# A change to a kernel

A Trainium2 kernel in raw Bass. Each change is traced through the code before it is run; then its result is given, and at the end why.

## The inputs

From the reference program:

~~~python
D_MODEL = 1024
BATCH = 1
SEQ = 2048
DEPTH = 1
CTX_LEN = 256
GRID_W = 64
EXPAND = 2
MIX_WIDTH = EXPAND * D_MODEL
HGRN_WIDTH = MIX_WIDTH // 2
FOURIER_WIDTH = MIX_WIDTH - HGRN_WIDTH
HGRN_HEAD_DIM = 128
HGRN_HEADS = HGRN_WIDTH // HGRN_HEAD_DIM
FOURIER_GROUPS = 4
FOURIER_GROUP_DIM = FOURIER_WIDTH // FOURIER_GROUPS
IN_WIDTH = 5 * HGRN_WIDTH + 2 * FOURIER_WIDTH
CHUNK = 32
POS_BASE = 10000.0
EPS = 1e-6
F_MIN = 1e-6
kernel_name = "hybrid_hgrn2_fnet_prefix"
F32 = jnp.float32
_drawn_inputs = setup_inputs
def setup_inputs(seed: int = 0) -> dict:
    key = jax.random.key(seed)
    ks = jax.random.split(key, 14)
    d = D_MODEL
    nrm = lambda k, s: jax.random.normal(k, s, dtype=F32)
    return {
        "x": nrm(ks[0], (BATCH, SEQ, d)),
        "c": nrm(ks[1], (BATCH, d)),
        "ctx": nrm(ks[2], (BATCH, CTX_LEN, d)),
        "c_ctx": nrm(ks[3], (d,)),
        "norm_w": 1.0 + 0.02 * nrm(ks[4], (DEPTH, d)),
        "w_ada": 0.5 * d ** -0.5 * nrm(ks[5], (DEPTH, d, 3 * d)),
        "b_ada": 0.01 * nrm(ks[6], (DEPTH, 3 * d)),
        "w_in": d ** -0.5 * nrm(ks[7], (DEPTH, d, IN_WIDTH)),
        "lower_bounds": 1.0 + 0.1 * nrm(ks[8], (2, DEPTH, HGRN_WIDTH)),
        "hgrn_norm_w": 1.0 + 0.02 * nrm(ks[9], (DEPTH, HGRN_WIDTH)),
        "w_fourier": FOURIER_GROUP_DIM ** -0.5 * nrm(ks[10], (DEPTH, FOURIER_GROUPS, FOURIER_GROUP_DIM, FOURIER_GROUP_DIM)),
        "b_fourier": 0.01 * nrm(ks[11], (DEPTH, FOURIER_WIDTH)),
        "w_out": MIX_WIDTH ** -0.5 * nrm(ks[12], (DEPTH, MIX_WIDTH, d)),
        "final_norm_w": 1.0 + 0.02 * nrm(ks[13], (d,)),
    }
def setup_inputs(seed=0):
    import zlib
    import numpy as np
    out = dict(_drawn_inputs(seed))
    spreads = {}
    factors = {'ctx': 51.148,
     'c_ctx': 64.0,
     'norm_w': 8.0,
     'b_ada': 8.0,
     'hgrn_norm_w': 27.864,
     'b_fourier': 51.017,
     'final_norm_w': 7.815}
    for name, (base, spread) in spreads.items():
        noise = np.random.default_rng([zlib.crc32(name.encode()), seed]).standard_normal(out[name].shape)
        drawn = base * np.exp(spread * noise) if base else spread * noise
        out[name] = __import__('jax').numpy.asarray(drawn.astype(out[name].dtype))
    for name, factor in factors.items():
        out[name] = (out[name] * factor).astype(out[name].dtype)
    return out
~~~

## The kernel

This version passes the check below. Parts that the changes do not touch are left out, as marked.

~~~python
from contextlib import ExitStack
from dataclasses import dataclass
import concourse.bass as bass
import numpy as np
from concourse import mybir
from concourse.alu_op_type import AluOpType as ALU
F32 = mybir.dt.float32
F32R = mybir.dt.float32r
U8 = mybir.dt.uint8
ACT = mybir.ActivationFunctionType
AX = mybir.AxisListType
P = 128
D = 1024
SEQ = 2048
# ... lines 15 to 17 left out
HEADS = 8
HG = HEADS * P
FG = 4
FC = 256
FW = FG * FC
MIX = HG + FW
NT = SEQ // P
GRP = 512
# ... lines 26 to 30 left out
DMA = 16
# ... lines 32 to 41 left out
def wait_count(engine, sem, n):
    if n > 0:
        engine.wait_ge(sem, n)
def row_on_all(ap_1d, n):
    return ap_1d.rearrange("(o n) -> o n", o=1).to_broadcast([P, n])
class Room:
    def __init__(self, nc, stage):
        self.nc, self.stage, self.stack, self.sems = nc, stage, ExitStack(), []
# ... lines 50 to 53 left out
    def clear(self, pool, but=()):
# ... lines 55 to 58 left out
    def sb(self, name, shape, dt=F32):
        return self.stack.enter_context(self.nc.sbuf_tensor(f"{self.stage}_{name}", shape, dt))
    def at(self, name, shape, offset, dt=F32):
        return self.nc.alloc_sbuf_tensor_at(f"{self.stage}_{name}", shape, dt, offset=offset)
# ... lines 63 to 65 left out
    def ps(self, name, shape=(P, GRP), dt=F32):
        return self.stack.enter_context(self.nc.psum_tensor(f"{self.stage}_{name}", list(shape), dt))
    def sem(self, name):
        s = self.stack.enter_context(self.nc.semaphore(f"{self.stage}_{name}"))
        self.sems.append(s)
        return s
PIECES = {
# ... lines 73 to 81 left out
H_GROUP = KT * GRP * 4
N_BLOCKS = HG // W
KB = 1024
WORK = 78 * KB
HALF_LINE = 64
@dataclass
class Handover:
# ... lines 89 to 99 left out
    mid_here: object
    wave_fills: int
    first_fills: int
    all_fills: int
    keys_stored: int
# ... lines 105 to 111 stand in the diff
    HC = KT * CTX * 4
    VALUE_BLOCK = (0, 1, 5, 14)
# ... lines 114 to 118 left out
    EVEN_N, ODD_N = (HALF + 2) // EVENS, HALF // ODDS
# ... lines 120 to 165 left out
    here = [r.at(f"here{i}", [P, GRP], spare + 2 * KB * i) for i in range(2)]
    both = [r.at(f"both{i}", [P, GRP], spare + (4 + 2 * i) * KB) for i in range(2)]
    there = r.at("there", [P, GRP + 1], spare + 8 * KB)
    mid_out = r.at("mid_out", [2 * FG, EVEN_N], spare + 10304)
    mid_rows = r.at("mid_rows", [FG, HALF + 2], spare)
    mid_low_rows = r.at("mid_low_rows", [FG, HALF + 2], spare + 4160)
    mid_half = r.at("mid_half", [FG, QUART + 1], spare + 8320)
    mid_st = r.at("mid_st", [MID_K, HALF], spare + 4160, F32R)
# ... lines 174 to 179 stand in the diff
    stage2 = [r.at(f"stage2{b}", [P, D], h_base + (NG + 3) * H_GROUP + 4096 * b) for b in range(4)]
    stage_c = [r.at(f"stage_c{b}", [P, D], hc_base + HC + 4096 * b) for b in range(CT)]
    row0 = [r.at(f"row0{b}", [P, H], h_base + 2048 * b) for b in range(4)]
# ... lines 183 to 191 left out
    stat = r.at("stat", [P, TILES, 3], little + 800)
    ps_row = [bank[1][i * P // 4:(i + 1) * P // 4, :] for i in range(4)]
# ... lines 194 to 199 stand in the diff
    ps_mid = bank[4][0:2 * FG, 0:EVEN_N]
    cond_in, small_in, masks_in_sem, col_in = (r.sem(n) for n in ("cond_in", "small_in", "masks_in", "col_in"))
    w_mod_in = [r.sem(f"w_mod_in{i}") for i in range(8)]
# ... lines 203 to 208 stand in the diff
     inv_done, normed, turned, modulated, split_hi, split_done) = (r.sem(n) for n in (
         "cleared", "ident_done", "consts_set", "silu_done", "exp_done", "lb_done", "row_done", "rows_copied", "vec_done", "vec_added", "mod_ready", "coded",
# ... lines 211 to 241 left out
    @block.gpsimd
    def _(pool):
        pool.memset(ident[:], 0.0).then_inc(cleared, 1)
# ... lines 245 to 250 stand in the diff
            pool.wait_ge(paired, i + 1)
            pool.dma_start(tokens[0][k * P:(k + 1) * P, at:at + GRP], both[i % 2][:]).then_inc(pair_stored[i % 2], DMA)
            pool.dma_start(tokens[1][k * P:(k + 1) * P, at:at + GRP], here[i % 2][:]).then_inc(pair_stored[i % 2], DMA)
        for i in range(2):
            pool.wait_ge(pair_stored[i], PAIRS * DMA)
        pool.wait_ge(mid_stored, EVENS * DMA)
        pool.dma_start(mid_rows[:], waves_mid[0:FG, :]).then_inc(mid_here, DMA)
        pool.dma_start(mid_low_rows[:], waves_mid[FG:2 * FG, :]).then_inc(mid_here, DMA)
        pool.wait_ge(mid_here, 2 * DMA)
# ... lines 260 to 274 left out
    def _(sp):
# ... lines 276 to 296 left out
        def load_tokens(s):
# ... lines 298 to 303 left out
            sp.dma_start(slot(s)[1][:, 0:n], tokens[odd][k * P:(k + 1) * P, at:at + n]).then_inc(token_here[s % 4], DMA)
# ... lines 305 to 314 left out
        for k in range(KT // 2, KT):
# ... lines 316 to 321 stand in the diff
        for t in range(8, 12):
# ... lines 323 to 362 left out
    def _(v):
# ... lines 364 to 414 left out
        def pair_tokens(i):
# ... lines 416 to 429 stand in the diff
            v.wait_ge(w_raw_here[k % 4], (k // 4 + 1) * DMA)
# ... lines 431 to 435 left out
            left, right = w_raw[k % 4][:, :, 1:P], w_raw[k % 4][:, :, 2 * P - 1:P:-1]
# ... lines 437 to 439 left out
            nc.vector.tensor_tensor(w_fold[k][:, :, 1:P], left, right, ALU.add).then_inc(w_folded, 1)
# ... lines 441 to 569 left out
    def _(act):
# ... lines 571 to 577 left out
            act.wait_ge(sq_done, t + 1)
            nc.scalar.activation(stat[:, t, 1:2], stat[:, t, 0:1], ACT.Sqrt, scale=1.0 / D, bias=eps[:, 0:1]).then_inc(root_done, 1)
# ... lines 580 to 585 stand in the diff
        def modulate_rows(g):
            for k in range(KT):
# ... lines 588 to 590 left out
                nc.scalar.activation(tmp[e % TMP][:], bank[4 + e % 4][:], ACT.Identity, scale=mod_mul[:, k, 0:1],
# ... lines 592 to 680 left out
        for half in range(P // GRID_W):
            act.dma_start(col[half * GRID_W:(half + 1) * GRID_W, :], col_code).then_inc(col_in, DMA)
        act.dma_start(masks[:], masks_in).then_inc(masks_in_sem, DMA)
# ... lines 684 to 693 left out
        modulate_rows(0)
        for t in range(4, 8):
# ... lines 696 to 701 stand in the diff
        for f in range(2, 4):
            evacuate_rows(0, f)
        copy_gate()
        modulate_rows(2)
        for t in range(12, TILES):
# ... lines 707 to 712 stand in the diff
            evacuate_rows(0, f)
        evacuate_context_value(0)
# ... lines 715 to 774 left out
    @block.tensor
    def _(pe):
        def turn_rows(g, first=0, end=KT):
            for k in range(first, end):
                e = g * KT + k
# ... lines 780 to 785 stand in the diff
                        pe.wait_ge(normed, t + 1)
                    last = nc.tensor.transpose(bank[4 + e % 4][:, u * P:(u + 1) * P], xs[t][:, k * P:(k + 1) * P], ident[:])
                last.then_inc(turned, 1)
        def turn_context():
            pe.wait_ge(normed, TILES)
            for f in range(KT // 2):
                pe.wait_ge(modulated, T_FILLS + f - 3)
                for half in range(2):
# ... lines 794 to 846 left out
        def context_state(h):
# ... lines 848 to 851 left out
            for d in range(2):
                for t in range(CT):
# ... lines 854 to 859 stand in the diff
            for k in range(KT):
# ... lines 861 to 878 left out
        def wave_step(s):
# ... lines 880 to 886 left out
            for group in range(FG):
# ... lines 888 to 893 left out
                done = mm3(nc, wave_bank(n_fill)[:, 0:size], w_high[k][:, group, :], w_low[k][:, group, :], high[:, 0:size], low[:, 0:size],
# ... lines 895 to 897 left out
            if not odd:
# ... lines 899 to 902 left out
                done = nc.tensor.matmul(ps_mid[0:FG, :], w_mid[:, k, 0:FG], low[:, 0:size], start=False, stop=k == KT - 1)
# ... lines 904 to 926 left out
        for g in range(1, NG):
# ... lines 928 to 933 stand in the diff
        value_fill(0, KT)
# ... lines 935 to 987 left out
LEVELS = (BASE, 16, 32, 64)
MASKED = 3
def score_masks():
    s, t = np.arange(P)[:, None], np.arange(P)[None, :]
    masks = np.zeros((P, 2, MASKED, P), np.uint8)
# ... lines 993 to 1015 left out
def heads(nc, block, r, front_room, work, spare, bank, handed, w_in, one_minus_lb, ident, masks, h_hi, h_lo, states, value_rows, scratch, o_rows):
    PROD, OPS, GATED, CHAIN, TOT = 8, 6, 7, 5, 5
    KEYS_T, INC, OUT = 6, 7, 8
    BANK_OF = (1, 2, 2, 2)
    PARTS = [slice(at, at + 32) for at in range(0, P, 32)]
# ... lines 1021 to 1030 left out
    HC, VALUES, QUERY_W, RAW, GATE_W, OUT_ROWS, LITTLE = (work + i * KB for i in (60, 44, 28, 0, 8, 24, 76))
# ... lines 1032 to 1114 left out
        at = 2 * GRP // BASE - 2 * GRP // b
# ... lines 1116 to 1122 left out
    def outputs(pe, h, g):
        n, b = NG * h + g, g % 2
        for d in range(2):
            wait_count(pe, copied[d], MASKED * n + MASKED)
            wait_count(pe, chained[d], CHAIN * n + TPG)
            for t in range(TPG):
# ... lines 1129 to 1131 left out
                done = nc.tensor.matmul(ps[d][2][:, t, :], tile(query_far[d], t), state[d][:, before, :], start=g < NG // 2, stop=True)
# ... lines 1133 to 1238 left out
    def _(pe):
# ... lines 1240 to 1275 left out
        def step(h, g, last):
# ... lines 1277 to 1307 left out
            for t in range(TPG):
                for side in range(2):
                    for d in range(2):
                        done = nc.tensor.matmul(ps[d][2][PARTS[2 * d + side], t, (1 - d) * 64:(2 - d) * 64], joint_key(d)[:, 2 * t + d, side, :],
# ... lines 1312 to 1316 left out
            for d in range(2):
# ... lines 1318 to 1320 left out
                for t in range(TPG):
                    done = nc.tensor.transpose(ps[d][0][:, t, :], tile(key_far[d], t), ident[:])
                done.then_inc(product[d], 1)
            project_half(h, g, 8)
            for d in range(2):
                wait_count(pe, key_t_copied[d], n + 1)
                wait_count(pe, copied[d], MASKED * n + 2)
                for t in range(TPG):
                    done = nc.tensor.matmul(ps[d][1][:, t, :], key_t[d][:, t, :], value[d][b][:, t, :], start=True, stop=True)
# ... lines 1330 to 1581 left out
HALF, QUART = SEQ // 2, SEQ // 4
TAIL_ROOM = 207 * KB + 256
SPARE = 12 * KB
MID_AT = 32
MID_K = 2 * MID_AT + FG
QT = QUART // P
def wave_tables():
# ... lines 1589 to 1597 left out
    ang = 2 * np.pi * (c[:, None] * c[None, :P] % FC) / FC
    chan = np.stack([np.cos(ang), np.sin(ang)]) / np.sqrt(SEQ * FC)
    last = np.zeros((FG, FC, FG))
    last[np.arange(FG), :, np.arange(FG)] = (-1.0) ** c / np.sqrt(SEQ * FC)
    by_row = lambda m: m.reshape(len(m), FC // P, P, -1).transpose(2, 0, 1, 3).reshape(P, -1)
    sign = (-1.0) ** np.arange(QUART)
    return (tab.reshape(-1, P, QUART).transpose(1, 0, 2).astype(np.float32),
# ... lines 1605 to 1611 stand in the diff
    F_FIRST = 6
    FOLD, SMALL_W, TAB = 0, 64 * KB + HALF_LINE, 80 * KB + 2 * HALF_LINE
    PARTS, ROWS, LITTLE = 144 * KB + 2 * HALF_LINE, 176 * KB + 3 * HALF_LINE, 204 * KB + 3 * HALF_LINE
    TAB_PLACE = (0, 2, 1, 3)
    def at(name, shape, offset, dt=F32):
        return r.at(name, shape, base + offset, dt)
# ... lines 1618 to 1622 left out
    u = [[at(f"u{i}{b}", [P, HALF + 1], FOLD + (2 * b + i) * u_slot) for b in range(2)] for i in range(2)]
    halves = [at(f"halves{i}", [P, QUART + 1], FOLD + 4 * u_slot + 2112 * i) for i in range(2)]
    fold_hi, fold_lo = (at(n, [P, SEQ], FOLD + HALF_LINE + 33280 + 8 * KB * i, F32R) for i, n in enumerate(("fold_hi", "fold_lo")))
# ... lines 1626 to 1637 stand in the diff
    sine = at("sine", [P, 2, QUART], ROWS)
    y = at("y", [P, SEQ], ROWS + 4 * KB)
    g = [at(f"g{c}", [P, SEQ], ROWS + (12 + 8 * c) * KB) for c in range(CC)]
    raw_sign_row, sign_row = at("raw_sign_row", [1, 2], LITTLE + 2 * KB + 288), at("sign_row", [1, 2], LITTLE + 2 * KB + 320, F32R)
    mid_hi, mid_lo = (at(n, [1, FC], LITTLE + i * KB, F32R) for i, n in enumerate(("mid_hi", "mid_lo")))
    sign_cols = at("sign_cols", [P, QT, 2], LITTLE + 2 * KB, F32R)
    raw_sign = at("raw_sign", [P, QT, 2], LITTLE + 2 * KB + 32)
    mid_in = at("mid_in", [P, 1], LITTLE + 2 * KB + 352)
    mid_col = at("mid_col", [FG, 1], LITTLE + 2 * KB + 384)
# ... lines 1647 to 1660 left out
    res_gate, fnw, work, tmp = (at(n, [P, D], ROWS + (8 + 4 * i) * KB) for i, n in enumerate(("res_gate", "fnw", "work", "tmp")))
    row, col = (at(n, [P, H], ROWS + (24 + 2 * i) * KB) for i, n in enumerate(("row", "col")))
    hn = at("hn", [P, HEADS], LITTLE + 2 * KB + 96)
    eps = at("eps", [P, 1], LITTLE + 2 * KB + 128)
# ... lines 1665 to 1688 stand in the diff
    w_hi_done, w_lo_done = sems("w_hi_done", "w_lo_done")
    f_here = [r.sem(f"f_here{i}") for i in range(3)]
    f_hi_done, f_lo_done, f_used = sems("f_hi_done", "f_lo_done", "f_used")
    o_here, x_here, out_stored = ([r.sem(f"{n}{b}") for b in range(2)] for n in ("o_here", "x_here", "out_stored"))
    rows_here, hn_here, eps_set = sems("rows_here", "hn_here", "eps_set")
    summed, squared, reduced, rooted, inverted, scaled, gated, turned, a_hi_done, a_lo_done, a_used = sems(
        "summed", "squared", "reduced", "rooted", "inverted", "scaled", "gated", "turned", "a_hi_done", "a_lo_done", "a_used")
    coded, products_used, residual, row_squared, row_rooted, row_inverted, finished = sems(
# ... lines 1697 to 1723 left out
    def _(pool):
# ... lines 1725 to 1727 left out
        def load_w(k):
            pool.dma_start(w_raw[k][:], w_view[k]).then_inc(w_here[k], DMA)
# ... lines 1730 to 1743 left out
        r.clear(pool, but=LATE)
        heads_room.clear(pool, but=LATE)
    @block.sync
    def _(sp):
        def pieces_stored(n):
            heads_done = 2 * n + 2
            for sem in left.proj_stored:
                sp.wait_ge(sem, min(left.units_of_head * heads_done, left.all_units) // 2 * DMA)
        def load_u(n):
# ... lines 1753 to 1760 stand in the diff
        def store_y(n, c):
            at = n * FC + c * P
            sp.wait_ge(y_gated, 2 * n + c + 1)
            sp.dma_start(y_f[at:at + P, :], g[c][:]).then_inc(stored[c], DMA)
        def load_table(a):
            sp.dma_start(tab_raw[a][:], tables_in[:, TABLE_AT[a]:TABLE_AT[a] + TIMES[a]]).then_inc(table_here[a], DMA)
# ... lines 1767 to 1771 left out
        def load_o(t):
            tok, b = slice(t * P, (t + 1) * P), t % 2
            for d in range(2):
                sp.dma_start(o[d][b][:], o_rows[d][tok, :]).then_inc(o_here[b], DMA)
            sp.dma_start(ga[b][:], gate_a[:, tok].rearrange("(h p) t -> p h t", p=P)).then_inc(o_here[b], DMA)
        def load_x(t):
            tok, b = slice(t * P, (t + 1) * P), t % 2
            sp.dma_start(x[b][:], x_rows[tok, :]).then_inc(x_here[b], DMA)
# ... lines 1780 to 1787 stand in the diff
            part = middle[i // 2 * FG:(i // 2 + 1) * FG, :]
            sp.dma_start(mid_st[i * MID_AT:i * MID_AT + FG, :].bitcast(F32), part).then_inc(mid_here, DMA)
        sp.dma_start(mid_col[:], middle_col).then_inc(mid_here, DMA)
# ... lines 1791 to 1796 stand in the diff
            sp.dma_start(dst[:], src).then_inc(small_here, DMA)
        load_table(3)
        pieces_stored(0)
        for c in range(CC):
            load_g(0, c)
        load_u(1)
        for n in range(FG):
            if n < FG - 1:
# ... lines 1805 to 1812 stand in the diff
                    sp.wait_ge(stored[c], (FG - 1) * DMA)
                load_f(0)
                load_f(1)
            for c in range(CC):
# ... lines 1817 to 1822 left out
        for d in range(2):
            sp.wait_ge(left.o_stored[d], left.steps * DMA)
# ... lines 1825 to 1834 left out
        for half in range(P // GRID_W):
# ... lines 1836 to 1853 left out
    def _(v):
        def fold_again(n, a):
            src, op = u[a // 2][n % 2], (ALU.add, ALU.subtract, ALU.subtract, ALU.add)[a]
            out = array(fold, a)
            if a == 0:
                v.wait_ge(u_here[n % 2], (n // 2 + 1) * 2 * DMA)
                half = halves[0][:, 0:QUART + 1]
# ... lines 1861 to 1868 left out
            if a == 2:
                half = halves[1][:, 0:QUART + 1]
# ... lines 1871 to 1881 left out
        def split_fold_low(n, a):
            v.wait_ge(fold_hi_done, 4 * n + a + 1)
            nc.vector.tensor_tensor(array(fold_lo, a), array(fold, a), array(fold_hi, a).bitcast(F32), ALU.subtract).then_inc(fold_lo_done, 1)
        def split_table_low(i):
            a = A_ORDER[i]
            v.wait_ge(table_hi_done, i + 1)
            nc.vector.tensor_tensor(tab_lo[a][:], tab_raw[a][:], tab_hi[a][:].bitcast(F32), ALU.subtract).then_inc(table_lo_done, 1)
# ... lines 1889 to 1900 stand in the diff
            nc.vector.tensor_tensor(p_lo[a][:, t:t + 2, :], ps_p[f % 4], p_hi[a][:, t:t + 2, :].bitcast(F32),
                                    ALU.subtract).then_inc(p_lo_done, 1)
# ... lines 1903 to 2078 left out
    def _(act):
        def split_fold_high(n, a):
            act.wait_ge(fold_done, 5 * n + (a + 1 if a < 3 else 5))
            wait_count(act, p_done, 8 * n)
            nc.scalar.activation(array(fold_hi, a), array(fold, a), ACT.Copy).then_inc(fold_hi_done, 1)
        def split_table_high(i):
            a = A_ORDER[i]
# ... lines 2086 to 2102 stand in the diff
            nc.scalar.activation(p_hi[a][:, t:t + 2, :], ps_p[f % 4], ACT.Copy).then_inc(p_hi_done, 1)
        def copy_sine(n, c, odd):
# ... lines 2105 to 2107 left out
            nc.scalar.activation(sine[:, odd, :], ps_y[2 + odd][:], ACT.Copy).then_inc(sine_copied, 1)
        def copy_top(n, c):
# ... lines 2110 to 2112 left out
            nc.scalar.activation(y[:, HALF:HALF + 1], ps_top[:, 0:1], ACT.Copy).then_inc(top_copied, 1)
# ... lines 2114 to 2143 left out
        act.wait_ge(left.proj_done, left.all_units)
# ... lines 2145 to 2152 left out
        act.wait_ge(small_here, len(small) * DMA)
        nc.scalar.activation(sign_cols[:], raw_sign[:], ACT.Copy).then_inc(signs_ready, 1)
        nc.scalar.activation(sign_row[:], raw_sign_row[:], ACT.Copy).then_inc(signs_ready, 1)
        for n in range(FG):
# ... lines 2157 to 2163 stand in the diff
            for f in range(8):
                if n == 0 and f == 2:
                    for sem in left.proj_stored:
                        act.wait_ge(sem, left.all_units // 2 * DMA)
                if n == 0 and f == 4:
                    for d in range(2):
                        act.wait_ge(left.o_stored[d], left.steps * DMA)
# ... lines 2171 to 2226 left out
                root(t + 2)
        for b in range(2):
# ... lines 2229 to 2258 stand in the diff
            for f in range(8):
                a = f // 2
                if f % 2 == 0:
                    pe.wait_ge(fold_lo_done, 4 * n + a + 1)
                wait_count(pe, p_lo_done, 8 * n + max(f - 3, 0))
                if f == 3:
                    pe.wait_ge(mid_lo_done, n + 1)
                for t in range(2):
                    tile = f % 2 * 2 + t
                    at = slice(a * QUART + tile * P, a * QUART + (tile + 1) * P)
                    done = mm3(nc, ps_p[f % 4][:, t, :], fold_hi[:, at], fold_lo[:, at],
                               cw_hi[:, a // 2, :], cw_lo[:, a // 2, :], True, a >= 2)
                    if a < 2:
                        at = slice((1 - a) * QUART + tile * P, (1 - a) * QUART + (tile + 1) * P)
                        done = nc.tensor.matmul(ps_p[f % 4][:, t, :], mid_st[:, at], mid_w[:], start=False, stop=True)
                done.then_inc(p_done, 1)
        def waves(n, c):
# ... lines 2276 to 2280 left out
            for a in A_ORDER:
# ... lines 2282 to 2286 left out
                if a % 2:
                    for t in range(QT):
                        done = mm3(nc, ps_y[a][:], p_hi[a][:, t, ch], p_lo[a][:, t, ch], tab_hi[a][:, t, :], tab_lo[a][:, t, :],
                                   t == 0, t == QT - 1)
                else:
                    for i, out in enumerate((slice(0, EIGHTH), slice(EIGHTH, QUART))):
                        for t in range(QT // 2):
                            at = i * QT // 2 + t
                            done = mm3(nc, ps_y[a][:, out], p_hi[a][:, at, ch], p_lo[a][:, at, ch], tab_hi[a][:, t, out], tab_lo[a][:, t, out],
                                       t == 0, t == QT // 2 - 1 and (a, i) != (0, 0))
                        if a == i == 0:
                            nc.tensor.matmul(ps_y[0][:, out], mid_hi[0:1, ch], signs, start=False, stop=False)
                            done = nc.tensor.matmul(ps_y[0][:, out], mid_lo[0:1, ch], signs, start=False, stop=True)
# ... lines 2300 to 2322 left out
        def a_part(t, half):
# ... lines 2324 to 2332 left out
            if half:
                last.then_inc(a_used, 1)
        def turn_heads(t):
            pe.wait_ge(scaled, t + 1)
            wait_count(pe, gated, t)
            for k in range(KT):
                last = nc.tensor.transpose(ps_t[k // 4][:, k % 4, :], o[0][t % 2][:, k * P:(k + 1) * P], ident[:])
# ... lines 2340 to 2347 stand in the diff
            if n == 0:
                pe.wait_ge(left.proj_copied, left.all_units)
            channels(n)
            if n == 0:
                for d in range(2):
                    pe.wait_ge(left.o_copied[d], left.steps)
# ... lines 2354 to 2361 stand in the diff
        f_part(1, 0, F_FIRST)
# ... lines 2363 to 2377 left out
def program(nc, x, ctx, w_ada, b_ada, w_in, w_fourier, w_out, final_norm_w, conds, b_ada_cols, norm_w_cols, bounds_cols,
            hgrn_cols, b_fourier_cols, row_codes, col_code, masks_in, tables, chan_tables, sign_cols, sign_row, out):
# ... lines 2380 to 2385 stand in the diff
    tokens = [scratch(f"token_{name}", (D, HALF)) for name in ("sums", "differences")]
    waves_even, waves_odd, waves_mid = scratch("waves_even", (FG * P, HALF + 2)), scratch("waves_odd", (FG * P, HALF)), scratch("waves_mid", (2 * FG, HALF + 2))
    o_rows = [scratch(f"head_out{d}", (SEQ, HG)) for d in range(2)]
    pieces = {name: scratch(f"piece_{name}", (HG, SEQ)) for name in PIECES}
    y_f = scratch("fourier_out", (FW, SEQ))
    with Room(nc, "all") as r, Room(nc, "head") as heads_room:
        ident = r.sb("ident", [P, P])
        r.sb("lead", [P, HALF_LINE], U8)
# ... lines 2394 to 2400 stand in the diff
            masks = s.at("masks", [P, 2, MASKED, P], work + WORK, U8)
            one_minus_lb = s.at("one_minus_lb", [P, 2, HEADS], work + WORK + 2 * MASKED * P)
            h_hi = [s.at(f"h_hi{g}", [P, KT, GRP], base + g * H_GROUP, F32R) for g in range(NG)]
            h_lo = [s.at(f"h_lo{g}", [P, KT, GRP], base + (NG + g) * H_GROUP, F32R) for g in range(NG)]
        with nc.Block() as block:
            with Room(nc, "front") as front_room:
# ... lines 2407 to 2423 stand in the diff
def position_codes():
# ... lines 2425 to 2431 left out
def kernel(**inputs):
# ... lines 2433 to 2436 left out
    tables, chan_tables, sign_cols, sign_row = wave_tables()
# ... lines 2438 to 2456 left out
~~~

## The check

Each version is built for the chip and then run in the instruction-level simulator with its race detector on. The run must end, and the outputs must be finite and agree with the reference within bounds. A version can fail by a data race, a semaphore race, a deadlock, NaN or inf, wrong values, a read of memory that it has not written, or a refusal by the build. The simulator fills memory that was never written with NaN and refuses most reads of bytes that still belong to an earlier tile. The race detector takes semaphore waits and drains, with what follows from them, as order. Queue order serves between TensorE's matmuls and transposes, except in the row-tile case below; on another engine it does not order a compute instruction's write after an earlier compute instruction's read, whatever the distance. It also counts as data races, when nothing orders them, two engines on one PSUM bank and 32-partition quadrant, reads included; two matmuls from different row tiles of one tiling mode into one bank and quadrant; and two Pool instructions in which different Q7 cores both read or both write the same 16 partitions, the cores being counted from each operand's start partition. A wait on an engine's compute instruction covers its earlier compute instructions. Most reads of SBUF or PSUM bytes last written under another tensor's name are refused, padding included.

## Change 1, to the kernel above

~~~diff
--- before.py
+++ after.py
@@ -105,7 +105,8 @@
     queries_stored: int
     all_stored: int
 def front(nc, block, r, work, spare, bank, x_rows, ctx_rows, w_ada, w_in, conds, b_ada, b_ada_cols, norm_w_cols, bounds_cols, row_codes, col_code, masks_in,
-          ident, masks, one_minus_lb, h_base, h_hi, h_lo, states, value_rows, tokens, waves_even, waves_odd, waves_mid, middle, middle_col, pair_stored, mid_here, pieces, gate_row):
+          ident, masks, one_minus_lb, h_base, h_hi, h_lo, states, value_rows, tokens, waves_even, waves_odd, waves_mid, middle, middle_col, pair_stored, mid_here, pieces, gate_row,
+          chan_in, w_fourier, wave_w, wave_w_mid, wave_w_out):
     H = D // 2
     CT = CTX // P
     NB = N_BLOCKS
@@ -174,6 +175,13 @@
     w_gate = [r.at(f"w_gate{k}", [P, D], h_base + (2 + k // 4 * NG) * H_GROUP + k % 4 * 4 * KB) for k in range(KT)]
     gate_bias = r.at("gate_bias", [1, D], work)
     gate_part = r.at("gate_part", [P, W], little + KB)
+    CC = FC // P
+    chan_all = r.at("chan", [P, 2 * CC * P + FG * CC * FG], spare)
+    chan = chan_all[:, 0:2 * CC * P].rearrange("p (i k c) -> p i k c", i=2, k=CC)
+    chan_mid = chan_all[:, 2 * CC * P:].rearrange("p (n k c) -> p n k c", n=FG, k=CC)
+    w_four = r.at("w_four", [P, FG, CC, FC], spare + 2176)
+    wave_w_st = [r.at(f"wave_w_st{i}", [P, 2 * FC], work + (56 + 2 * i) * KB) for i in range(2)]
+    wave_w_mid_st = [r.at(f"wave_w_mid_st{i}", [FG, 2 * FC], spare + 2176 + 4 * KB * i) for i in range(2)]
     silu_wide = r.at("silu_wide", [P, KT, P // 4], little + KB)
     w_mod = [r.at(f"w_mod{k}", [P, 2 * D], h_base + at * H_GROUP + k % 2 * 8 * KB) for k, at in enumerate((1, 1, NG + 1, NG + 1, 2, 2, NG + 2, NG + 2))]
     stage1 = [r.at(f"stage1{b}", [P, D], h_base + 3 * H_GROUP + 4096 * b) for b in range(4)]
@@ -194,6 +202,7 @@
     ps_turned = bank[0][:].rearrange("p (c n) -> p c n", n=P)
     ps_vec = bank[0][:].rearrange("p (c i s) -> p i c s", c=TPG, i=TPG)[:, :, :, 0:2]
     ps_gate = [bank[7][i * P // 4:(i + 1) * P // 4, 0:W] for i in range(TPG)]
+    ps_wave_w, ps_wave_w_mid = bank[6:8], bank[5]
     ps_z = bank[4][:].rearrange("p (d t) -> p d t", d=2)
     ps_kt = bank[6][:].rearrange("p (d t k) -> p d t k", d=2, t=CT)
     ps_s = bank[7][:, 0:2 * P].rearrange("p (d e) -> p d e", d=2)
@@ -203,6 +212,8 @@
     x_in = [r.sem(f"x_in{t}") for t in range(TILES)]
     w_here, gate_bias_in, gate_out = (r.sem(n) for n in ("w_here", "gate_bias_in", "gate_out"))
     w_gate_in = [r.sem(f"w_gate_in{k}") for k in range(KT)]
+    chan_here, w_four_here, wave_w_done, wave_w_copied, wave_w_mid_copied = (r.sem(n) for n in (
+        "chan_here", "w_four_here", "wave_w_done", "wave_w_copied", "wave_w_mid_copied"))
     stored = [r.sem(f"stored{i}") for i in range(2)]
     s_out = r.sem("s_out")
     (cleared, ident_done, consts_set, silu_done, exp_done, lb_done, row_done, rows_copied, vec_done, vec_added, mod_ready, coded, sq_done, root_done,
@@ -245,6 +256,14 @@
         pool.wait_ge(cleared, 1)
         pool.affine_select(out=ident[:], in_=ident[:], compare_op=ALU.not_equal, fill=1.0, base=0,
                            pattern=[[-1, P]], channel_multiplier=1).then_inc(ident_done, 1)
+        for i in range(2):
+            for n in (2 * i, 2 * i + 1):
+                pool.wait_ge(wave_w_copied, n + 1)
+                pool.dma_start(wave_w[n * P:(n + 1) * P, :], wave_w_st[n % 2][:]).then_inc(wave_w_out, DMA)
+            pool.wait_ge(wave_w_mid_copied, i + 1)
+            for n in (2 * i, 2 * i + 1):
+                pool.dma_start(wave_w_mid[n * FG:(n + 1) * FG, :], wave_w_mid_st[i][:, n % 2 * FC:(n % 2 + 1) * FC]).then_inc(wave_w_out, DMA)
+        pool.wait_ge(wave_w_out, 2 * FG * DMA)
         pool.memset(there[:, GRP:GRP + 1], 0.0).then_inc(row_set, 1)
         for i in range(PAIRS):
             at, k = i // KT * GRP, i % KT
@@ -316,6 +335,8 @@
             load_mod(k)
         for t in range(4, 8):
             load_x(t)
+        sp.dma_start(chan_all[:], chan_in).then_inc(chan_here, DMA)
+        sp.dma_start(w_four[:].rearrange("p n c d -> p (n c) d"), w_fourier.rearrange("(c p) d -> p c d", p=P)).then_inc(w_four_here, DMA)
         sp.wait_ge(row_done, 1)
         for k in range(KT):
             sp.dma_start(w_gate[k][:], w_ada[0][k * P:(k + 1) * P, 2 * D:3 * D]).then_inc(w_gate_in[k], DMA)
@@ -416,14 +437,14 @@
             b, g, k = i % 2, i // KT, i % KT
             wait_count(v, pair_stored[b], i // 2 * 2 * DMA)
             wait_count(v, paired, i)
+            if i == 0:
+                v.wait_ge(row_set, 1)
             nc.vector.tensor_tensor(here[b][:], h_hi[g][:, k, :].bitcast(F32), h_lo[g][:, k, :].bitcast(F32), ALU.add)
             if g:
                 nc.vector.tensor_tensor(there[:, GRP:GRP + 1], h_hi[3][:, k, 0:1].bitcast(F32), h_lo[3][:, k, 0:1].bitcast(F32), ALU.add)
             nc.vector.tensor_tensor(there[:, 0:GRP], h_hi[3 - g][:, k, :].bitcast(F32), h_lo[3 - g][:, k, :].bitcast(F32),
                                     ALU.add).then_inc(summed, 1)
             v.wait_ge(summed, i + 1)
-            if i == 0:
-                v.wait_ge(row_set, 1)
             nc.vector.tensor_tensor(both[b][:], here[b][:], there[:, GRP:0:-1], ALU.add)
             nc.vector.tensor_tensor(here[b][:], here[b][:], there[:, GRP:0:-1], ALU.subtract).then_inc(paired, 1)
         def fold_wave_weights(k):
@@ -580,6 +601,13 @@
         def copy_rows():
             act.wait_ge(row_done, 1)
             nc.scalar.activation(rows_sc[:], bank[1][:], ACT.Copy).then_inc(rows_copied, 1)
+        def copy_wave_weights(i):
+            for n in (2 * i, 2 * i + 1):
+                act.wait_ge(wave_w_done, n + 1)
+                if i:
+                    act.wait_ge(wave_w_out, 4 * DMA)
+                nc.scalar.activation(wave_w_st[n % 2][:], ps_wave_w[n % 2][:], ACT.Copy).then_inc(wave_w_copied, 1)
+            nc.scalar.activation(wave_w_mid_st[i][:], ps_wave_w_mid[0:FG, :], ACT.Copy).then_inc(wave_w_mid_copied, 1)
         def copy_gate():
             act.wait_ge(gate_row_done, 1)
             nc.scalar.activation(gate_part[:], bank[7][:, 0:W], ACT.Copy).then_inc(gate_copied, 1)
@@ -696,6 +724,7 @@
             root(t)
         for f in range(2):
             evacuate_rows(0, f)
+        copy_wave_weights(0)
         modulate_rows(1)
         for t in range(8, 12):
             root(t)
@@ -707,6 +736,7 @@
             root(t)
         for f in range(4, 6):
             evacuate_rows(0, f)
+        copy_wave_weights(1)
         modulate_rows(3)
         modulate_context()
         for f in range(6, 8):
@@ -780,6 +810,10 @@
                 wait_count(pe, modulated, e - 3)
                 if (g, k) == (2, 3):
                     pe.wait_ge(gate_copied, 1)
+                if g % 2 and k == 1:
+                    pe.wait_ge(wave_w_mid_copied, g // 2 + 1)
+                if g % 2 and k in (2, 3):
+                    pe.wait_ge(wave_w_copied, g - 2 + k)
                 for u in range(TPG):
                     t = g * TPG + u
                     if k == 0:
@@ -854,6 +888,19 @@
                     last = nc.tensor.matmul(ps_s[:, d, :], key_t[:, d, t, :], v_ctx[:, t, h * P:(h + 1) * P],
                                             start=t == 0, stop=t == CT - 1)
             last.then_inc(s_done, 1)
+        def wave_weights(n):
+            pe.wait_ge(chan_here, DMA)
+            pe.wait_ge(w_four_here, DMA)
+            for i in range(2):
+                for half in (slice(0, P), slice(P, FC)):
+                    for k in range(CC):
+                        nc.tensor.matmul(ps_wave_w[n % 2][:, i * FC + half.start:i * FC + half.stop], chan[:, i, k, :], w_four[:, n, k, half],
+                                         start=k == 0, stop=k == CC - 1)
+            for half in (slice(0, P), slice(P, FC)):
+                for k in range(CC):
+                    done = nc.tensor.matmul(ps_wave_w_mid[0:FG, n % 2 * FC + half.start:n % 2 * FC + half.stop], chan_mid[:, n, k, :], w_four[:, n, k, half],
+                                            start=k == 0, stop=k == CC - 1)
+            done.then_inc(wave_w_done, 1)
         def residual_gate():
             pe.wait_ge(consts_set, 2)
             pe.wait_ge(gate_bias_in, DMA)
@@ -928,6 +975,9 @@
             first_values(g - 1)
             if g == 2:
                 residual_gate()
+            else:
+                wave_weights(g - 1)
+                wave_weights(g)
             turn_rows(g)
         turn_context()
         first_values(NG - 1)
@@ -1605,7 +1655,7 @@
             np.concatenate([by_row(chan), by_row(last)], axis=1).astype(np.float32),
             np.broadcast_to(sign.reshape(QT, P).T[:, :, None], (P, QT, 2)).astype(np.float32),
             sign[None, :].astype(np.float32))
-def tail(nc, block, r, heads_room, base, bank, left, ident, tables_in, chan_in, sign_cols_in, sign_row_in, w_fourier, b_cols_in, waves_even, waves_odd, middle, middle_col, gate_f, gate_a, y_f,
+def tail(nc, block, r, heads_room, base, bank, left, ident, tables_in, sign_cols_in, sign_row_in, wave_w, wave_w_mid, wave_w_out, b_cols_in, waves_even, waves_odd, middle, middle_col, gate_f, gate_a, y_f,
          x_rows, row_codes, col_code, w_out, o_rows, gate_row, hgrn_cols_in, final_norm_w, out_rows):
     CC = FC // P
     H = D // 2
@@ -1626,12 +1676,8 @@
     fold = at("fold", [P, SEQ], FOLD + HALF_LINE + 33280 + 16 * KB)
     mid_st = at("mid_st", [MID_K, HALF], FOLD + HALF_LINE + 33280 + 24 * KB, F32R)
     mid_w = at("mid_w", [MID_K, FC], FOLD + 33280 + 28 * KB + 2 * HALF_LINE, F32R)
-    mid_w_whole = at("mid_w_whole", [FG, FC], FOLD + 33280 + 29 * KB + 2 * HALF_LINE)
-    chan_all = at("chan", [P, 2 * CC * P + FG * CC * FG], SMALL_W)
-    chan = chan_all[:, 0:2 * CC * P].rearrange("p (i k c) -> p i k c", i=2, k=CC)
-    chan_mid = chan_all[:, 2 * CC * P:].rearrange("p (n k c) -> p n k c", n=FG, k=CC)
-    w = at("w", [P, CC, FC], SMALL_W + 4 * KB)
-    cw = at("cw", [P, FC], SMALL_W + 6 * KB)
+    mid_w_whole = [at(f"mid_w_whole{b}", [FG, FC], FOLD + 33280 + (29 + b) * KB + 2 * HALF_LINE) for b in range(2)]
+    cw = [at(f"cw{b}", [P, 2, FC], SMALL_W + 2 * KB * b) for b in range(2)]
     cw_hi, cw_lo = (at(n, [P, 2, FC], SMALL_W + HALF_LINE + (8 + 4 * i) * KB, F32R) for i, n in enumerate(("cw_hi", "cw_lo")))
     p_hi = [at(f"p_hi{a}", [P, QT, FC], PARTS + 4 * KB * a, F32R) for a in range(4)]
     p_lo = [at(f"p_lo{a}", [P, QT, FC], PARTS + 16 * KB + 4 * KB * a, F32R) for a in range(4)]
@@ -1665,24 +1711,23 @@
     stat = at("stat", [P, 3, HEADS], LITTLE + 2 * KB + 160)
     fin = at("fin", [P, 3], LITTLE + 2 * KB + 256)
     ps_y = bank[0:4]
-    ps_p, ps_w = ([bank[i][:].rearrange("p (t n) -> p t n", t=2) for i in banks] for banks in ((4, 5, 7, 6), (6, 7)))
-    ps_mid_w = ps_w[1][0:FG, 1, :]
+    ps_p = [bank[i][:].rearrange("p (t n) -> p t n", t=2) for i in (4, 5, 7, 6)]
+    ps_mid = bank[6][0:1, 0:FC]
     ps_top = bank[4]
     ps_o = [bank[6:8], bank[4:6], bank[0:2]]
     ps_t = [bank[2 + i][:].rearrange("p (k n) -> p k n", n=P) for i in range(2)]
     def sems(*names):
         return (r.sem(n) for n in names)
-    chan_here, small_here = sems("chan_here", "small_here")
+    small_here = r.sem("small_here")
     u_here = [r.sem(f"u_here{b}") for b in range(2)]
     mid_w_cleared, mid_cleared, mid_here = sems("mid_w_cleared", "mid_cleared", "mid_here")
-    w_four_here = r.sem("w_four_here")
+    cw_here = [r.sem(f"cw_here{b}") for b in range(2)]
     table_here = [r.sem(f"table_here{a}") for a in range(4)]
     g_here, stored = ([r.sem(f"{n}{c}") for c in range(CC)] for n in ("g_here", "stored"))
     half_done = r.sem("half_done")
     once_done, fold_done, fold_hi_done, fold_lo_done, set_once = sems("once_done", "fold_done", "fold_hi_done", "fold_lo_done", "set_once")
     table_hi_done, table_lo_done, signs_ready = sems("table_hi_done", "table_lo_done", "signs_ready")
-    cw_done, cw_copied, cw_hi_done, cw_lo_done, mid_done, mid_hi_done, mid_lo_done = sems(
-        "cw_done", "cw_copied", "cw_hi_done", "cw_lo_done", "mid_done", "mid_hi_done", "mid_lo_done")
+    cw_hi_done, cw_lo_done, mid_done, mid_hi_done, mid_lo_done = sems("cw_hi_done", "cw_lo_done", "mid_done", "mid_hi_done", "mid_lo_done")
     p_done, p_hi_done, p_lo_done = sems("p_done", "p_hi_done", "p_lo_done")
     y_done, sine_copied, combined, top_done, top_copied, y_gated = sems("y_done", "sine_copied", "combined", "top_done", "top_copied", "y_gated")
     w_here = [r.sem(f"w_here{k}") for k in range(2 * KT)]
@@ -1753,8 +1798,12 @@
             group = slice(n * P, (n + 1) * P)
             sp.dma_start(u[0][n % 2][:], waves_even[group, 0:HALF + 1]).then_inc(u_here[n % 2], DMA)
             sp.dma_start(u[1][n % 2][:, 0:HALF], waves_odd[group, :]).then_inc(u_here[n % 2], DMA)
-        def load_w(n):
-            sp.dma_start(w[:], w_fourier[n * FC:(n + 1) * FC, :].rearrange("(c p) d -> p c d", p=P)).then_inc(w_four_here, DMA)
+        def load_cw(n):
+            if n >= 2:
+                sp.wait_ge(mid_done, n - 1)
+                sp.wait_ge(cw_lo_done, 2 * (n - 1))
+            sp.dma_start(cw[n % 2][:].rearrange("p i d -> p (i d)"), wave_w[n * P:(n + 1) * P, :]).then_inc(cw_here[n % 2], DMA)
+            sp.dma_start(mid_w_whole[n % 2][:], wave_w_mid[n * FG:(n + 1) * FG, :]).then_inc(cw_here[n % 2], DMA)
         def load_g(n, c):
             at = n * FC + c * P
             sp.dma_start(g[c][:], gate_f[at:at + P, :]).then_inc(g_here[c], DMA)
@@ -1780,8 +1829,8 @@
             wait_count(sp, coded, t)
             sp.dma_start(row[:], row_codes[tok, :]).then_inc(x_here[b], DMA)
         sp.wait_ge(left.proj_done, left.all_units)
-        load_w(0)
-        sp.dma_start(chan_all[:], chan_in).then_inc(chan_here, DMA)
+        sp.wait_ge(wave_w_out, 2 * FG * DMA)
+        load_cw(0)
         load_u(0)
         sp.wait_ge(mid_cleared, 1)
         for i in range(3):
@@ -1791,6 +1840,7 @@
         load_table(0)
         load_table(2)
         load_table(1)
+        load_cw(1)
         for d in range(2):
             sp.wait_ge(left.product[d], left.all_products)
         for dst, src in small:
@@ -1805,8 +1855,7 @@
                 if n + 2 < FG:
                     sp.wait_ge(fold_lo_done, 4 * (n + 1))
                     load_u(n + 2)
-                sp.wait_ge(cw_done, 2 * n + 2)
-                load_w(n + 1)
+                    load_cw(n + 2)
             else:
                 sp.wait_ge(p_done, 8 * FG)
                 for c in range(CC):
@@ -1889,12 +1938,12 @@
         def split_cw_low(n, i):
             v.wait_ge(cw_hi_done, 2 * n + i + 1)
             if i:
-                nc.vector.tensor_tensor(mid_w[MID_AT:MID_AT + FG, :], ps_mid_w, mid_w[0:FG, :].bitcast(F32), ALU.subtract)
-            nc.vector.tensor_tensor(cw_lo[:, i], ps_w[i][:, 0, :], cw_hi[:, i].bitcast(F32), ALU.subtract).then_inc(cw_lo_done, 1)
+                nc.vector.tensor_tensor(mid_w[MID_AT:MID_AT + FG, :], mid_w_whole[n % 2][:], mid_w[0:FG, :].bitcast(F32), ALU.subtract)
+            nc.vector.tensor_tensor(cw_lo[:, i], cw[n % 2][:, i, :], cw_hi[:, i].bitcast(F32), ALU.subtract).then_inc(cw_lo_done, 1)
         def split_middle_low(n):
             v.wait_ge(mid_hi_done, n + 1)
             wait_count(v, top_done, 2 * n)
-            nc.vector.tensor_tensor(mid_lo[0:1, :], ps_w[0][0:1, 0, :], mid_hi[0:1, :].bitcast(F32), ALU.subtract).then_inc(mid_lo_done, 1)
+            nc.vector.tensor_tensor(mid_lo[0:1, :], ps_mid, mid_hi[0:1, :].bitcast(F32), ALU.subtract).then_inc(mid_lo_done, 1)
         def split_p_low(n, f):
             a, t = f // 2, f % 2 * 2
             v.wait_ge(p_hi_done, 8 * n + f + 1)
@@ -2086,17 +2135,14 @@
             act.wait_ge(table_here[a], DMA)
             nc.scalar.activation(tab_hi[a][:], tab_raw[a][:], ACT.Copy).then_inc(table_hi_done, 1)
         def split_cw_high(n, i):
-            act.wait_ge(cw_done, 2 * n + i + 1)
+            act.wait_ge(cw_here[n % 2], (n // 2 + 1) * 2 * DMA)
             wait_count(act, p_done, 8 * n)
-            if i == 0:
-                nc.scalar.activation(cw[:], ps_w[0][:, 0, :], ACT.Copy).then_inc(cw_copied, 1)
-            else:
+            if i:
                 if n == 0:
                     act.wait_ge(mid_w_cleared, 1)
-                nc.scalar.activation(mid_w_whole[:], ps_mid_w, ACT.Copy).then_inc(cw_copied, 1)
-                nc.scalar.activation(mid_w[2 * MID_AT:2 * MID_AT + FG, :], ps_mid_w, ACT.Copy)
-                nc.scalar.activation(mid_w[0:FG, :], ps_mid_w, ACT.Copy)
-            nc.scalar.activation(cw_hi[:, i], ps_w[i][:, 0, :], ACT.Copy).then_inc(cw_hi_done, 1)
+                nc.scalar.activation(mid_w[2 * MID_AT:2 * MID_AT + FG, :], mid_w_whole[n % 2][:], ACT.Copy)
+                nc.scalar.activation(mid_w[0:FG, :], mid_w_whole[n % 2][:], ACT.Copy)
+            nc.scalar.activation(cw_hi[:, i], cw[n % 2][:, i, :], ACT.Copy).then_inc(cw_hi_done, 1)
         def split_p_high(n, f):
             a, t = f // 2, f % 2 * 2
             act.wait_ge(p_done, 8 * n + f + 1)
@@ -2157,7 +2203,7 @@
             last = n == FG - 1
             act.wait_ge(mid_done, n + 1)
             wait_count(act, top_done, 2 * n)
-            nc.scalar.activation(mid_hi[0:1, :], ps_w[0][0:1, 0, :], ACT.Copy).then_inc(mid_hi_done, 1)
+            nc.scalar.activation(mid_hi[0:1, :], ps_mid, ACT.Copy).then_inc(mid_hi_done, 1)
             if last:
                 split_w_high(0)
                 split_w_high(1)
@@ -2229,30 +2275,15 @@
             act.wait_ge(out_stored[b], NT // 2 * DMA)
     @block.tensor
     def _(pe):
-        def channel_weights(n):
-            pe.wait_ge(w_four_here, (n + 1) * DMA)
-            if n:
-                pe.wait_ge(mid_lo_done, n)
-                pe.wait_ge(cw_lo_done, 2 * n)
-                pe.wait_ge(p_lo_done, 8 * n)
-            for i in range(2):
-                for half in (slice(0, P), slice(P, FC)):
-                    for k in range(CC):
-                        done = nc.tensor.matmul(ps_w[i][:, 0, half], chan[:, i, k, :], w[:, k, half],
-                                                start=k == 0, stop=k == CC - 1)
-                if i:
-                    for half in (slice(0, P), slice(P, FC)):
-                        for k in range(CC):
-                            done = nc.tensor.matmul(ps_mid_w[:, half], chan_mid[:, n, k, :], w[:, k, half],
-                                                    start=k == 0, stop=k == CC - 1)
-                done.then_inc(cw_done, 1)
         def middle(n):
-            pe.wait_ge(cw_copied, 2 * n + 2)
+            pe.wait_ge(cw_here[n % 2], (n // 2 + 1) * 2 * DMA)
             pe.wait_ge(mid_here, 4 * DMA)
+            wait_count(pe, p_lo_done, 8 * n)
+            wait_count(pe, mid_lo_done, n)
             pe.wait_ge(cw_lo_done, 2 * n + 2)
             pe.wait_ge(fold_done, 5 * n + 1)
-            nc.tensor.matmul(ps_w[0][0:1, 0, :], mid_in[:], cw[:], start=True, stop=False)
-            nc.tensor.matmul(ps_w[0][0:1, 0, :], mid_col[:], mid_w_whole[:], start=False, stop=True).then_inc(mid_done, 1)
+            nc.tensor.matmul(ps_mid, mid_in[:], cw[n % 2][:, 0, :], start=True, stop=False)
+            nc.tensor.matmul(ps_mid, mid_col[:], mid_w_whole[n % 2][:], start=False, stop=True).then_inc(mid_done, 1)
         def channels(n):
             if n:
                 pe.wait_ge(top_copied, 2 * n)
@@ -2340,8 +2371,6 @@
             last.then_inc(turned, 1)
         for d in range(2):
             pe.wait_ge(left.key_t_copied[d], left.steps)
-        pe.wait_ge(chan_here, DMA)
-        channel_weights(0)
         left.outputs(pe, HEADS - 1, NG - 1)
         for n in range(FG):
             middle(n)
@@ -2354,8 +2383,6 @@
                 pe.wait_ge(small_here, len(small) * DMA)
                 pe.wait_ge(signs_ready, 2)
             waves(n, 0)
-            if n < FG - 1:
-                channel_weights(n + 1)
             waves(n, 1)
         f_part(0, 0, F_FIRST)
         pe.wait_ge(top_copied, 2 * FG)
@@ -2380,6 +2407,7 @@
     def scratch(name, shape):
         return nc.dram_tensor(name, shape, F32).ap()
     gate_row = scratch("residual_gate", (1, D))
+    wave_w, wave_w_mid = scratch("wave_weights", (FG * P, 2 * FC)), scratch("wave_weights_mid", (FG * FG, FC))
     states = [scratch(f"context_state{d}", (HG, P)) for d in range(2)]
     value_rows = scratch("value_rows", (SEQ, HG))
     middle, middle_col = scratch("middle", (2 * FG, HALF)), scratch("middle_col", (FG, 1))
@@ -2394,7 +2422,7 @@
         base = r.slab("room", TAIL_ROOM)
         spare = r.slab("spare", SPARE)
         pair_stored = [r.sem(f"pair_stored{i}") for i in range(2)]
-        mid_here = r.sem("mid_here")
+        mid_here, wave_w_out = r.sem("mid_here"), r.sem("wave_w_out")
         bank = [r.ps(f"bank{i}") for i in range(8)]
         work = base + 128 * KB + 3 * HALF_LINE
         with Room(nc, "hidden") as s:
@@ -2407,17 +2435,17 @@
                 handed = front(nc, block, front_room, work, spare, bank, x[0], ctx[0], w_ada, w_in, conds, b_ada, b_ada_cols, norm_w_cols,
                                bounds_cols, row_codes, col_code, masks_in, ident, masks, one_minus_lb, base, h_hi, h_lo, states,
                                value_rows, tokens, waves_even, waves_odd, waves_mid, middle, middle_col, pair_stored,
-                               mid_here, pieces, gate_row)
+                               mid_here, pieces, gate_row, chan_tables, w_fourier[0].rearrange("g c d -> (g c) d"), wave_w, wave_w_mid, wave_w_out)
                 left = heads(nc, block, heads_room, front_room, work, spare, bank, handed, w_in, one_minus_lb, ident, masks, h_hi, h_lo,
                              states, value_rows, pieces, o_rows)
             with Room(nc, "tail") as tail_room:
-                late = tail(nc, block, tail_room, heads_room, base, bank, left, ident, tables, chan_tables, sign_cols, sign_row,
-                            w_fourier[0].rearrange("g c d -> (g c) d"), b_fourier_cols, waves_even, waves_odd, middle, middle_col,
+                late = tail(nc, block, tail_room, heads_room, base, bank, left, ident, tables, sign_cols, sign_row,
+                            wave_w, wave_w_mid, wave_w_out, b_fourier_cols, waves_even, waves_odd, middle, middle_col,
                             pieces["gate_f"], pieces["gate_a"], y_f, x[0], row_codes, col_code, w_out, o_rows, gate_row, hgrn_cols, final_norm_w, out[0])
         with nc.Block() as block:
             @block.gpsimd
             def _(pool):
-                for sem in (*late, *pair_stored, mid_here):
+                for sem in (*late, *pair_stored, mid_here, wave_w_out):
                     pool.sem_clear(sem)
 def as_columns(v):
     return np.ascontiguousarray(np.asarray(v).reshape(-1, P).T)
~~~

### Trace

1. Hunks in diff order.
 - `front` gains five arguments.
 - New SBUF tensors: `chan_all`, `w_four` and `wave_w_mid_st` in `spare`, and `wave_w_st` at `work + 56 KB`.
 - `ps_wave_w` names banks 6 and 7, `ps_wave_w_mid` bank 5. Five front semaphores are added.
 - Pool stores the wave weights to DRAM before the `there` memset. SP loads `chan_all` and `w_four`.
 - The `row_set` wait moves to the top of `pair_tokens(0)`.
 - ACT gains `copy_wave_weights(0)` and `(1)`. PE gains `wave_weights` and waits in `turn_rows`.
 - In the tail, `cw` and `mid_w_whole` become double buffers loaded by `load_cw`. `channel_weights`, `cw_done` and `cw_copied` go, and `ps_mid` is bank 6.
 - `program` adds the two scratch tensors and `wave_w_out`, cleared in the last block.

2. Bytes in `spare` (12288). `chan_all` has 512 + 32 = 544 floats = 2176 bytes, at 0 to 2176. `w_four` is 4·2·256·4 = 8192 bytes, at 2176 to 10368. `wave_w_mid_st[0]` is 2176 to 4224, which is exactly group 0 of `w_four`; `[1]` is 6272 to 8320, group 2. Does ACT overwrite weights still needed? The middle copy with i = 0 follows `wave_w_done` 2, so groups 0 and 1 are finished; with i = 1 it follows 4. Groups 2 and 3 occupy 6272 to 10368, which copy 0 does not touch. Closed by `act.wait_ge(wave_w_done, n + 1)`.

3. Later users of `spare`. `here[0]` covers 0 to 2048 and the `there` column lies at 10240, inside `w_four`. Pool now does `pool.wait_ge(wave_w_out, 2 * FG * DMA)` before the memset, and that follows all copies, hence all matmuls. Vector's first `here` write comes after `v.wait_ge(row_set, 1)`, now above it. In the old place that wait would have left `here[0]` unordered with the reads of `chan`; the move covers it. `mid_out` at 10304 overlaps the last 64 bytes of `w_four`, but it serves the wave results, which need pairs. Any other early user of `spare` is in lines left out.

4. Shapes. `w_fourier` viewed as `(c p) d` has eight c, with c = 2n + k, matching `[P, FG, CC, FC]`. Each matmul is 128×128 into 128 columns; two i and two halves fill 512 columns, one bank. The middle one is [128, 4] against [128, 128] into four partitions at `n % 2 * FC`. Groups are opened and closed one after another, so a later `start` clears written-bits but not data, which the Trainium skill's PSUM page states. The four partitions × 512 columns of bank 5 are complete after n = 1.

5. PSUM sharing with the turns, g = 1. e = 8, 9, 10, 11 take banks 4, 5, 6, 7. k = 1 waits `wave_w_mid_copied` 1, k = 2 and 3 wait `wave_w_copied` 1 and 2. For g = 3 these are 2, 3 and 4. Each bank's reader is therefore finished before its transpose.
 In the other direction, could `wave_weights(0)` write bank 6 while ACT still reads e = 6 of `modulate_rows(0)`? `first_values(0)` runs first on PE and multiplies `h` of group 0, whose eight k come out of those evacuations. Its waits are in lines left out. `residual_gate`, placed at the same point for g = 2, writes bank 7 with no `modulated` wait of its own, which fits that dependency. ACT reads bank 6 while PE is on banks 7 and 5: distinct banks.

6. Store and reuse. Pool issues two row stores and two middle stores for i = 0: 64 counts. ACT waits `wave_w_out` 4·16 before rewriting `wave_w_st`. Can the fifth store help meet that? It needs `wave_w_copied` 3, which comes after ACT's wait. No; the total is 8 stores, 128, equal to `2 * FG * DMA`.

7. A cycle in the front? ACT does `evacuate_rows(0, 0..1)`, then copy 0, then `modulate_rows(1)`. PE does `first_values(0)`, two `wave_weights`, then `turn_rows(1)`, blocking at k = 1 for copy 0. PE needs only the SP loads issued after x tiles 4 to 7. Pool was formerly parked on `paired` at this point, so nothing visible is delayed. `pair_tokens(0)` needs `h` of group 3, later than copy 1. The order is acyclic.

8. `wave_w_st` at work + 56 to 60 KB. The front's other tenants there are in lines left out and are not judged. In `heads`, VALUES starts at 44 KB and HC at 60 KB; the stores complete before `row_set`, hence before any pair.

9. Tail placement. `cw[0]`, `cw[1]` take SMALL_W + 0 to 4 KB, below `cw_hi` at 8 KB + 64. `mid_w_whole[1]` takes 64128 to 65152, below SMALL_W = 65600; `mid_w` ends at 33280 + 29 KB + 128 = 63104, where `mid_w_whole[0]` starts. `load_cw(0)` follows the `proj_done` wait, as `load_u` does, and the `wave_w_out` wait, so the DRAM rows are there.

10. Buffer reuse. `load_cw(2)` waits `mid_done` 1 and `cw_lo_done` 2; `load_cw(3)` waits 2 and 4. Readers of `cw[b]` are `middle` on PE, `cw_hi` on ACT and `cw_lo` on Vector; the `mid_w_whole` reads precede the i = 1 reads of `cw` on ACT and Vector, and on PE the `mid_w_whole` matmul carries `mid_done` itself. All are covered. `cw_here[b]` goes 32, then 64, matching `(n // 2 + 1) * 2 * DMA`, and the second load cannot satisfy the first waits. SP in trip n waits for work of group n or for earlier work, and groups 0 and 1 are loaded ahead, so no cycle arises.

11. Waits lost with `channel_weights`: `w_four_here`, `mid_lo_done` n, `cw_lo_done` 2n and `p_lo_done` 8n. `middle` now has the last two PSUM ones itself: `p_lo_done` 8n frees bank 6 from f = 7 and `mid_lo_done` n frees the old middle. For n = 0, `key_t_copied` remains ahead of it on PE; bank 6 was written at that point before, too. `channels` still waits `mid_lo_done` n + 1 at f = 3, bank 6. `waves(n, 1)` follows `waves(n, 0)`, which takes all four arrays.

12. New operands. The Vector subtract reads `mid_w_whole` and `mid_w[0:FG]`, both starting at partition 0, so one quadrant; `cw` and `cw_hi` likewise. `cw_hi` is rewritten after `p_done` 8n, and the Vector write follows `cw_hi_done`. `middle` reads F32 SBUF.

13. Clears. `wave_w_out` is cleared in the later block; the front's new semaphores have their waits early on PE, ACT and Pool. Total semaphore count cannot be formed.

14. Weighing. No fault follows from the printed lines. The riskiest access is Vector's first `here` write over `chan_all`, closed by the moved `v.wait_ge(row_set, 1)` with Pool's `wave_w_out` wait. The remaining risk is a hidden tenant of `spare` or `work + 56 KB`, which would show as a data race. The forecast is a pass.

Verdict before the run: it passes the check (chance of passing: 79 in 100).

### Result

The version passed the check. It also gave the right result on a Trainium2 chip.

## Why change 1 passed

A near version failed with a data race:

~~~text
RaceCondition: Single-core race (core 0)
WRITE(front_there_149) without proper synchronization with prior op READ(front_wave_w_mid_st1_170) that updates all_wave_w_out to 128, but this WRITE only waited on all_wave_w_out >= 64. The prior op is SDMA packets on SWDGE queue 0 (qPoolDynamic) engines 0,1,2,3 (#7 on engine 0).
Prior Instruction I-231 :  PL DMACopy out=[dt.float32@wave_weights_mid_set+3072:[[256, 4], [1, 256]]] in=[dt.float32@front_wave_w_mid_st1_170_set+256:[[512, 4], [1, 256]]] queue=qPoolDynamic mode=Copy oob_is_err=True cce_op=AluOpType.bypass single_packet=False ant_dge_precooked=False  update:S[all_wave_w_out]+=16
[cut]
~~~

From that version to this one:

~~~diff
--- before.py
+++ after.py
@@ -438,4 +438,6 @@
             wait_count(v, pair_stored[b], i // 2 * 2 * DMA)
             wait_count(v, paired, i)
+            if i == 0:
+                v.wait_ge(row_set, 1)
             nc.vector.tensor_tensor(here[b][:], h_hi[g][:, k, :].bitcast(F32), h_lo[g][:, k, :].bitcast(F32), ALU.add)
             if g:
@@ -444,6 +446,4 @@
                                     ALU.add).then_inc(summed, 1)
             v.wait_ge(summed, i + 1)
-            if i == 0:
-                v.wait_ge(row_set, 1)
             nc.vector.tensor_tensor(both[b][:], here[b][:], there[:, GRP:0:-1], ALU.add)
             nc.vector.tensor_tensor(here[b][:], here[b][:], there[:, GRP:0:-1], ALU.subtract).then_inc(paired, 1)
~~~

The place most likely to break is bytes 8192 to 8320 of `spare`. `there` occupies bytes 8192 to 10244 of it, and `wave_w_mid_st[1]` occupies 6272 to 8320, so they share 128 bytes. The last Pool store, n = 3, reads elements 256 to 511 of `wave_w_mid_st[1]`, bytes 7296 to 8320, on four partitions.

That store is the instruction in the message: its output offset 3072 is 3·4·256, and it brings `all_wave_w_out` to 128. Vector had inherited only `>= 64`, the count in `act.wait_ge(wave_w_out, 4 * DMA)`. In the near version `v.wait_ge(row_set, 1)` stood after the write of `there[:, 0:GRP]`, so nothing held that write until the store had read its bytes.

Here the wait stands before Vector's first writes of the pair buffers. Pool raises `row_set` only after `pool.wait_ge(wave_w_out, 2 * FG * DMA)`, which is 128 and means all eight stores have landed. The deciding rule is from the DMA page of the Trainium skill: only the full completion count shows that a DMA is done. The message names the pair. The old place was enough in the kernel before the change, where `row_set` only had to order the memset of the `there` column. The near version on a chip: not run.

The trace in hindsight. Step 3 decided it, by finding the moved wait and Pool's wait for `2 * FG * DMA`, which step 6 counts as 128, but it named the wrong access. It says "In the old place that wait would have left `here[0]` unordered with the reads of `chan`". The message names the write of `there` against the DMA read of `wave_w_mid_st[1]`. The earlier `here[0]` write was not reported; likely it was ordered through ACT, which waits `wave_w_done` 4 in copy 1 before `modulate_rows(3)`. Step 14 is false in the same way: "The riskiest access is Vector's first `here` write over `chan_all`"; it is `there` over the last mid store. The other numbers recount correctly. Steps 3, 5, 8 and 13 leave left-out lines open; the pass settles them for the simulator.

To carry over. When new staging buffers alias later tiles, intersect the byte ranges of each staging buffer's last DMA read with every later tile, and check that the wait for the full completion count precedes the first overlapping write, not merely a later one.
